# A change to a kernel

A Trainium2 kernel in raw Bass. Each change is traced through the code before it is run; then its result is given, and at the end why.

## The inputs

From the reference program:

~~~python
D_MODEL = 1024
BATCH = 1
SEQ = 512
DEPTH = 2
GRID_W = 64
CTX_LEN = 256
HEAD_DIM = 64
NA_HEADS = 4
NA_ROWS = 8
NA_COLS = 16
MLA_HEADS = 4
MLA_Q_LORA = 256
MLA_KV_LORA = 192
MLA_NOPE = 64
MLA_ROPE = 32
MLA_V = 64
SG_GROUPS = 4
SG_CHUNK = 128
SG_WIDTH = 256
GQA_HEADS = 4
GQA_KV_HEADS = 2
N_BRANCH = 4
BRANCH_WIDTH = 256
FFN_DIM = 2816
CONV_WIDTH = 3
Q_BLOCK = 128
ROPE_THETA = 10000.0
EPS = 1e-6
NEG_INF = -1e30
NA_IN = 3 * NA_HEADS * HEAD_DIM
MLA_IN = MLA_Q_LORA + MLA_KV_LORA + MLA_ROPE
SG_IN = 2 * SG_WIDTH
GQA_IN = (GQA_HEADS + 2 * GQA_KV_HEADS) * HEAD_DIM
IN_WIDTH = NA_IN + MLA_IN + SG_IN + GQA_IN
kernel_name = "hybrid_natten_mla_gmlp_gqa_diffusion_block"
~~~

The reference program's inputs, by name, type and shape:

~~~text
x: float32 [1, 512, 1024]
c: float32 [1, 1024]
ctx: float32 [1, 256, 1024]
c_ctx: float32 [1024]
w_ada: float32 [2, 1024, 6144]
b_ada: float32 [2, 6144]
w_in: float32 [2, 1024, 2272]
na_q_norm: float32 [2, 64]
na_k_norm: float32 [2, 64]
na_rpb: float32 [2, 4, 15, 31]
mla_cq_norm: float32 [2, 256]
mla_ckv_norm: float32 [2, 192]
mla_w_uq: float32 [2, 256, 384]
mla_w_ukv: float32 [2, 192, 512]
mla_q_norm: float32 [2, 96]
mla_k_norm: float32 [2, 96]
sg_v_norm: float32 [2, 256]
sg_w_s: float32 [2, 4, 128, 128]
sg_b_s: float32 [2, 4, 128]
gqa_q_norm: float32 [2, 64]
gqa_k_norm: float32 [2, 64]
w_branch: float32 [2, 4, 256, 1024]
w_gate: float32 [2, 4, 1024, 1024]
b_gate: float32 [2, 4, 1024]
w_out: float32 [2, 1024, 1024]
w_up: float32 [2, 1024, 5632]
conv_w: float32 [2, 3, 5632]
conv_b: float32 [2, 5632]
w_down: float32 [2, 2816, 1024]
~~~

## The kernel

This version passes the check below. Parts that the changes do not touch are left out, as marked.

~~~python
from contextlib import ExitStack
import concourse.bass as bass
from concourse import mybir
F32 = mybir.dt.float32
F32R = mybir.dt.float32r
ALU = mybir.AluOpType
ACT = mybir.ActivationFunctionType
AX = mybir.AxisListType
P = 128
D = 1024
KT = D // P
SEQ, CTX = 512, 256
T = SEQ + CTX
DEPTH = 2
GRID_W = 64
HD = 64
NHEAD = 4
# ... lines 18 to 20 left out
BW = KT * P
MLA_K = 96
EPS = 1e-6
NAW = 896
# ... lines 25 to 32 left out
N_BLOCKS = DEPTH * B_LAYER
# ... lines 34 to 42 left out
ROT_MLA = [(i // 16) * 16 + (i + 8) % 16 for i in range(32)]
ROT_GQA = [(i + 16) % 32 for i in range(32)]
SIGNALS = """
w_hi w_lo block_done sub_gemm out_half phase_pe phase_act phase_dve
ada_used sq_pass cc_zero sh_sum sh_row sh_tr sh_add scale_acc mod_step silu_c cc_loaded par_loaded rope_loaded const_loaded sg_loaded bias_loaded mask_loaded mask_step
# ... lines 48 to 54 stand in the diff
class Base:
    def __init__(self):
        self.v = {}
    def __getitem__(self, name):
        return self.v.get(name, 0)
# ... lines 60 to 62 left out
def width(l):
    return T if l < DEPTH - 1 else SEQ
def mod_tiles(l):
    return (ADA_T, 2) if l < DEPTH - 1 else (ADA_T - ADA_1, 1)
# ... lines 67 to 72 left out
class Unit:
    def __init__(self, kind, pair, heads, q0, keys, table):
        self.kind, self.pair, self.heads, self.q0, self.keys, self.table = kind, pair, heads, q0, keys, table
        self.n = sum(n for _, n in keys)
        self.groups = [(a, min(a + 4, 2 * self.n // P)) for a in range(0, 2 * self.n // P, 4)]
        self.stores = 2 if kind == "gs" else 1
# ... lines 79 to 83 left out
def units(l):
    out = []
    for kind in ("mla", "gs", "na"):
        for p, heads in enumerate(((0, 3), (1, 2)) if kind == "gs" else ((0, 1), (2, 3))):
            for j in range(SEQ // P):
                if kind == "na":
                    k0, n, tc = NA_WIN[j]
                    out.append(Unit(kind, p, heads, j * P, [(SEQ, CTX), (k0, n)], tc))
                else:
                    out.append(Unit(kind, p, heads, j * P, [(0, T)], None))
            if width(l) == T:
                for j in range(CTX // P):
                    out.append(Unit(kind, p, heads, SEQ + j * P, [(SEQ, CTX)], None))
    return out
def units_until(kind, l):
    return max(u for u, x in enumerate(units(l)) if x.kind == kind) + 1
def stores_before(us, u):
    return sum(x.stores for x in us[:u])
# ... lines 102 to 105 left out
def copies_before(us, u, dve):
    return sum(on_dve(x, g) == dve for x in us[:u] for g in range(len(x.groups)))
# ... lines 108 to 130 left out
def items(l):
    w = width(l)
    at = {x.name: t for t, x in enumerate(in_tiles(l))}
# ... lines 134 to 155 left out
def last_item(its, t):
    return max(i for i, x in enumerate(its) if any(src[0] == t for src in x.src))
def in_counts(l):
    its = items(l)
    n_rope = sum(i.rope is not None for i in its)
    return dict(sq=len(in_tiles(l)), sq_pair=sum(len(i.src) == 2 for i in its), ss=len(its), y0=len(its), y_sq=len(its), newton=2 * len(its),
                in_raw=len(in_tiles(l)), in_zn=sum(i.z for i in its), in_hi=4, in_lo=4, rope_shuf=n_rope,
                rope_step=3 * n_rope, kr_copy=3, sub_gemm=3, nv_copy=4, nv_tr=2, nv_store=2, tok_copy=3, sg_u=2, sg_act=1,
                sg_sq=width(l) // P, sg_y0=1, sg_step=4, sg_vn=width(l) // P, sg_mix=2, sg_add=2, sg_o=2, sg_hi=2,
                sg_lo=2)
def att_counts(l):
# ... lines 167 to 173 stand in the diff
                norm_lo=2 * KT)
def first_norm_counts():
    return dict(sq=KT, y0=1, y_sq=1, newton=2, norm_u=2 * KT, norm_hi=2 * KT, norm_lo=2 * KT)
FIRST_LOADS = (("scale", 0), ("scale", 1), ("x", 0), ("scale", 2), ("x", 1), ("scale", 3), ("x", 2), ("scale", 4),
               ("x", 3), ("scale", 5), ("scale", 6), ("scale", 7), ("shift", 0), ("w", 0), ("shift", 1), ("w", 1),
               ("shift", 2), ("shift", 3), ("shift", 4), ("shift", 5), ("shift", 6), ("shift", 7))
SHIFT_BATCHES = ((0, 2), (2, 4), (4, 8))
def shift_batch(j):
    return next(b for b, (j0, j1) in enumerate(SHIFT_BATCHES) if j < j1)
# ... lines 183 to 189 left out
def hybrid_backbone_kernel(nc, x_in, cc_in, cb_in, w_ada, w_mod, w_all, par, sg_gain, sg_ws, sg_bs, bias_na, mask_na,
                           adab_in, mats_in, rope_in, out):
    x_spill = nc.dram_tensor("x_spill", (P, KT * T), F32, kind="Internal").ap()
    es = ExitStack()
    with es:
# ... lines 195 to 198 left out
        XY = sb("XY", [P, KT * T])
        H_hi, H_lo = sb("H_hi", [P, KT, T], F32R), sb("H_lo", [P, KT, T], F32R)
        f_at = -(-nc.sbuf_base // 32) * 32
        F_hi, F_lo = sb("F_hi", [P, KT, T], F32R), sb("F_lo", [P, KT, T], F32R)
# ... lines 203 to 205 left out
        RA = sb("RA", [P, 7680])
        TM = sb("TM", [P, 5, T])
        PAR, MOD = sb("PAR", [P, N_PAR]), sb("MOD", [P, 2, ADA_T + ADA_1])
        CC, ADAB = sb("CC", [P, KT, 2]), sb("ADAB", [P, DEPTH * ADA_T])
        SGX = sb("SGX", [P, 1024])
# ... lines 211 to 214 left out
        X3 = XY[:, :].rearrange("p (k t) -> p k t", k=KT)
        TAB = XY[:, 0:NHEAD * NAW].rearrange("p (h n) -> p h n", h=NHEAD)
        SGG, MASK = SGX[:, 0:256], SGX[:, 0:NAW]
        SGW = SGX[:, 256:768].rearrange("p (h n) -> p h n", h=NHEAD)
        SGB = SGX[:, 768:1024].rearrange("p (h n) -> p h n", h=2)
# ... lines 220 to 226 stand in the diff
        SH_ROW = [TT[:, P * i:P * i + P] for i in range(2)]
        CCZ = TT[:, 2 * P:2 * P + 32 * KT].rearrange("p (k m) -> p k m", k=KT)
        SH_SUM = TT[:, 5 * P:5 * P + 2]
        Y0, RT = [XY[:, 3840:3840 + T], XY[:, 5376:5376 + T]], XY[:, 3840 + T:3840 + 2 * T]
        RAW = [TM[:, 2, :], TM[:, 3, :], XY[:, 2 * T:3 * T], XY[:, 3 * T:4 * T]]
        NVF = [XY[:, T * i:T * (i + 1)] for i in range(2)]
        MV = XY[:, 0:2 * T].rearrange("p (a b) -> p a b", a=6)
        SU = XY[:, 2 * T:4 * T].rearrange("p (a b) -> p a b", a=2)
        SGO = XY[:, 3072:3072 + T]
# ... lines 236 to 249 left out
        CB = [RA[:, 6656:6656 + BW], RA[:, 5632:5632 + BW]]
# ... lines 251 to 265 left out
        def f_store(f, ft, r0, r1, q0, kind):
            if kind == "na" and q0 < SEQ:
# ... lines 268 to 274 left out
        def f_pairs(f, unit, o):
            kind = unit.kind
            if kind == "gs":
                spots = [(HD * (h % 2), HD * (h % 2) + HD, 6 + h // 2) for h in unit.heads]
            else:
                spots = [(0, P, (2 if kind == "mla" else 0) + unit.pair)]
            return [(f_store(f, ft, r0, r1, unit.q0, kind), o_part(o, r0, r1, unit.q0, kind)) for r0, r1, ft in spots]
# ... lines 282 to 303 left out
        S = {n: sem(n) for n in SIGNALS}
# ... lines 305 to 309 left out
        cb_loaded = [sem("cb_loaded_latent"), sem("cb_loaded_context")]
        cb_first = [sem("cb_first_latent"), sem("cb_first_context")]
        block = es.enter_context(nc.Block())
        def wait(eng, name, value):
            if not isinstance(value, int) or value > 0:
                eng.wait_ge(S[name], value)
        def first(i):
            return isinstance(i, int) and i == 0
        def begin(eng, n, *others):
            for o in others:
                wait(eng, "phase_" + o, n)
# ... lines 321 to 330 left out
        def _(sp):
# ... lines 332 to 337 left out
            for c in range(2):
                sp.dma_start(CB[c], cb_in[c]).then_inc(cb_first[c], 16)
            for what, j in FIRST_LOADS:
# ... lines 341 to 344 left out
                elif what == "x":
                    k = 2 * T * j
                    sp.dma_start(XY[:, k:k + 2 * T], x_in[:, k:k + 2 * T]).then_inc(x_loaded[j], 16)
                else:
                    sp.dma_start(W_st[:, j, :], w_all[IN_BLOCKS[j]]).then_inc(w_loaded[j], 16)
            for l in range(DEPTH):
# ... lines 351 to 354 left out
                for v, stored in enumerate(MERGE_HEAD):
# ... lines 356 to 362 left out
            last = KT * (DEPTH * len(GROUPS) - 1) + 2 * (DEPTH - 1)
# ... lines 364 to 368 left out
        def _(pool):
            done_rope = [0]
            def rotate(l):
                tt = nc.gpsimd.tensor_tensor
                for it in items(l):
                    if it.rope is None:
                        continue
                    n = 3 * done_rope[0]
                    done_rope[0] += 1
                    pool.wait_ge(S["rope_shuf"], done_rope[0])
                    dl, s = rope_operands(it)
                    r0, r1 = (64, 96) if it.rope else it.rows
                    tt(s, s, ROPE[r0:r1, it.rope + 1, :], ALU.mult).then_inc(S["rope_step"], 1)
                    tt(dl, dl, ROPE[r0:r1, it.rope, :], ALU.mult).then_inc(S["rope_step"], 1)
                    pool.wait_ge(S["rope_step"], n + 2)
                    tt(dl, dl, s, ALU.add).then_inc(S["rope_step"], 1)
# ... lines 385 to 392 left out
                    for q in range(2):
                        pool.wait_ge(S["mod_acc"], i * (2 * streams) + (2 * ADA_T * l + streams * (q - 1)))
                        load_mod(q, i * 2 + (ADA_1 + ADA_T * l + q))
            pool.dma_start(ADAB[:, :], adab_in).then_inc(S["adab_loaded"], 16)
            pool.dma_start(MT[:, :, :], mats_in).then_inc(S["const_loaded"], 16)
# ... lines 398 to 404 stand in the diff
                wait(pool, "sg_lo", 2 * l)
                pool.dma_start(SGG, sg_gain[l]).then_inc(S["sg_loaded"], 16)
                pool.dma_start(SGW[:, :, :], sg_ws[l]).then_inc(S["sg_loaded"], 16)
                pool.dma_start(SGB[:, :, :], sg_bs[l]).then_inc(S["sg_loaded"], 16)
                if l:
                    pool.wait_ge(S["down_add"], KT * len(GROUPS) + 2)
                    pool.dma_start(PAR[:, :], par[l]).then_inc(S["par_loaded"], 16)
                    pool.dma_start(x_spill, XY[:, :]).then_inc(S["x_spilled"], 16)
                if l:
                    pool.wait_ge(S["x_spilled"], 16)
                wait(pool, "phase_pe", p0 + PH_IN)
                for f in (F_hi, F_lo):
                    nc.gpsimd.memset(f[HD:P, 3, :].bitcast(F32), 0.0).then_inc(S["f_zero"], 1)
# ... lines 418 to 438 stand in the diff
                w = width(l)
                for k0, k1, signal in ((0, 4, "x_head"), (4, KT - 1, "x_reloaded"), (KT - 1, KT, "x_reloaded")):
                    pool.wait_ge(S["y_lo"], KT * l + k1)
                    pool.dma_start(X3[:, k0:k1, 0:w], x3[:, k0:k1, 0:w]).then_inc(S[signal], 16)
                begin(pool, p0 + PH_MERGE + 1, "act", "dve")
        @block.tensor
        def _(pe):
# ... lines 446 to 453 left out
            def gemm(pi, w, slot, terms):
                n = len(terms)
                for s0, sn in segs(w)[::-1] if pi % 2 else segs(w):
                    for k, (c, r, m, hi, lo) in enumerate(terms):
                        for q, (x, y) in enumerate(((W_hi, hi), (W_hi, lo), (W_lo, hi))):
# ... lines 459 to 461 left out
            def gemm_k(pi, w, slot, k, n, hi, lo):
                for s0, sn in segs(w):
                    for q, (x, y) in enumerate(((W_hi, hi), (W_hi, lo), (W_lo, hi))):
# ... lines 465 to 467 left out
            def two_early_tiles(w, b, p):
                n_hi, n_lo = base["norm_hi"] - 2 * KT, base["norm_lo"] - 2 * KT
                for h, (s0, sn) in enumerate(halves(w)):
# ... lines 471 to 492 left out
            def shift_rows(j):
                pe.wait_ge(shift_loaded[j], 16)
                wait(pe, "sh_row", j - 1)
# ... lines 496 to 500 left out
            def shift_columns(j):
# ... lines 502 to 504 left out
                wait(pe, "sh_add", 2 * (b - 1))
# ... lines 506 to 549 left out
            def statistic(its, i):
                it = its[i]
                tile, _, _, mat = it.src[0]
# ... lines 553 to 556 left out
                wait(pe, "newton", base["newton"] + 2 * i - 1 if i else 0)
# ... lines 558 to 561 left out
            def in_stage(l, ph):
# ... lines 563 to 571 left out
                def part(pi, w, slot, terms, k0, k1):
                    for k in range(k0, k1):
                        c, r, m, hi, lo = terms[k]
# ... lines 575 to 695 left out
            def attention(l):
# ... lines 697 to 702 left out
                def scores(u):
                    wait(pe, "s_exp", base["s_exp"] + 2 * (u - 1) if u >= 2 else 0)
# ... lines 705 to 710 left out
                    else:
                        for c in range(0, n, 256):
                            if c == 512:
                                crossed[0] += 1
                                pe.wait_ge(S["s_cross"], crossed[0])
                            for i in range(2):
                                ins = chunk(u, i, c, min(256, n - c))
                                if c == 0 and i == 1 and n > 512:
                                    ins.then_inc(S["s_cross"], 1)
                    ins.then_inc(S["scores"], 1)
                def my_bank(*turn):
                    t = turns.index(turn)
                    if t >= 2:
                        what, u, g = turns[t - 2]
                        if what == "out":
                            pe.wait_ge(S["s_out"], base["s_out"] + u + 1)
                        else:
                            dve = on_dve(us[u], g)
                            n = copies_before(us, u, dve) + sum(on_dve(us[u], x) == dve for x in range(g + 1))
                            pe.wait_ge(S["s_pu" if dve else "s_pt"], base["s_pu" if dve else "s_pt"] + n)
                    return bank(6 + t % 2)
                def transposes(u, g):
                    first, stop = us[u].groups[g]
                    nk = us[u].n // P
                    pe.wait_ge(S["s_exp"], base["s_exp"] + 2 * u + (2 if stop > nk else 1))
# ... lines 736 to 740 left out
                    ins.then_inc(S["s_tr"], 1)
                def values(u):
                    b = my_bank("out", u, 0)
                    wait(pe, "s_pt", base["s_pt"] + copies_before(us, u + 1, False))
                    wait(pe, "s_pu", base["s_pu"] + copies_before(us, u + 1, True))
                    pe.wait_ge(S["s_rinv"], base["s_rinv"] + u + 1)
                    nk = us[u].n // P
                    for t in range(nk):
                        kt = us[u].column(P * t)[0] // P
                        for i, h in enumerate(us[u].heads):
                            _, _, v, c = operands(us[u].kind, h)
# ... lines 752 to 754 left out
                    for i, h in enumerate(us[u].heads):
# ... lines 756 to 758 left out
                    ins.then_inc(S["s_pv"], 1)
                pe.wait_ge(S["in_zn"], base["in_zn"] + z_after(items(l), 99))
                pe.wait_ge(S["rope_step"], base["rope_step"] + 3 * sum(x.rope is not None for x in items(l)))
                pe.wait_ge(S["kr_copy"], base["kr_copy"] + 3)
                pe.wait_ge(S["tok_copy"], base["tok_copy"] + 3)
                scores(0)
                pe.wait_ge(S["sg_add"], base["sg_add"] + 1)
                scores(1)
                pe.wait_ge(S["sg_add"], base["sg_add"] + 2)
                for u in range(len(us)):
                    for g in range(len(us[u].groups)):
                        if g == min(2, len(us[u].groups) - 1) and u + 2 < len(us):
                            scores(u + 2)
# ... lines 772 to 777 left out
            def merge(l, ph):
                w, b0 = width(l), done[0]
                def branches(i, u, b):
                    have_block(i * 10 + b)
                    for r in range(NBR):
                        wait(pe, "br_copy", i * 8 + (base["br_copy"] + NBR * u + r - 1))
                        gemm(2 + r % 2, w, b % 2, f_terms([256 * r, 256 * r + P], 2 * r)).then_inc(
                            S["sub_gemm" if r < NBR - 1 else "block_done"], 1)
                def gate(i, u, r, b):
                    have_block(i * 10 + b)
                    wait(pe, "gate_sig", i * 8 + (base["gate_sig"] + NBR * u + r - 1))
                    gemm(r % 2, w, b % 2, H_TERMS).then_inc(S["block_done"], 1)
                def body(i, _):
                    for u in range(2):
                        b = b0 + (NBR + 1) * u
                        if first(i) and u == 0:
                            for r in range(2):
                                gate(i, u, r, b + r)
                            begin(pe, ph, "act", "dve")
                            branches(i, u, b + 2)
                            for r in range(2, NBR):
                                gate(i, u, r, b + r + 1)
                            continue
                        branches(i, u, b)
                        for r in range(NBR):
                            gate(i, u, r, b + r + 1)
# ... lines 804 to 806 left out
            def out_tiles(w, k_tiles, free, made, pair_read, tail=False):
                b0 = done[0]
                def some(t, k0, k1):
                    have_block(b0 + t)
                    for k in range(k0, k1):
                        pe.wait_ge(S[made], base[made] - k_tiles + k + 1)
                        ins = gemm_k(t, w, (b0 + t) % 2, k, k_tiles, F_hi, F_lo)
# ... lines 814 to 820 left out
                def body(i, _):
                    for u in range(2):
# ... lines 823 to 825 left out
                        wait(pe, free, i * 2 + (base[free] + u - 1))
# ... lines 827 to 833 left out
                for h, (s0, sn) in enumerate(halves(w)):
                    for t in (KT - 2, KT - 1):
# ... lines 836 to 838 left out
                        for k in range(k_tiles):
                            for q, (x, y) in enumerate(((W_hi, F_hi), (W_hi, F_lo), (W_lo, F_hi))):
# ... lines 841 to 848 left out
            def ffn(l):
                w = width(l)
                for g, n in enumerate(GROUPS):
# ... lines 852 to 854 left out
                    def body(i, _):
                        for u in range(4):
# ... lines 857 to 859 left out
                            wait(pe, "up_conv", i * 4 + (base["up_conv"] + u - 3))
# ... lines 861 to 886 left out
        def _(act):
# ... lines 888 to 898 left out
            def square_of_x(k):
                act.wait_ge(x_loaded[k // 2], 16)
                wait(act, "sq_pass", k - 1)
                op(SQ[k % 2], X3[:, k, :], ACT.Square).then_inc(S["sq"], 1)
            def shift_row(j):
                act.wait_ge(S["ada_used"], j + 1)
                wait(act, "sh_tr", j - 1)
# ... lines 906 to 944 left out
            def in_stage(l, ph):
                begin(act, ph, "pe", "dve")
                wait(act, "x_spilled", 16 * l)
# ... lines 948 to 962 left out
                later = behind_root = None
                for what, t in events():
# ... lines 965 to 980 left out
                    if what == "gemm":
# ... lines 982 to 1006 left out
                        if later is not None:
                            compressed_hi(later)
                            later = None
                        if x.name == "gq1":
                            act.wait_ge(S["rope_step"], base["rope_step"] + 3)
# ... lines 1012 to 1018 left out
                    wait(act, "newton", base["newton"] + 2 * (t - 1) if t >= 2 else 0)
# ... lines 1020 to 1025 left out
                    if it.to == "cq" and l:
                        later = t
# ... lines 1028 to 1061 left out
            def attention(l):
                us, turns, w = units(l), bank_turns(units(l)), width(l)
                def exp(u, i):
                    n, e = us[u].n, 2 * (u % 2) + i
                    act.wait_ge(S["s_max"], base["s_max"] + u + 1)
                    if u >= 2:
                        act.wait_ge(S["s_tr"], base["s_tr"] + groups_before(us, u - 1))
# ... lines 1069 to 1076 stand in the diff
                    act.wait_ge(S["s_tr"], base["s_tr"] + groups_before(us, u) + g + 1)
                    wait(act, "s_pv", base["s_pv"] + u - 1 if u >= 2 else 0)
                    op(PT[u % 2][:, P * first:P * stop], bank(6 + turns.index(("tr", u, g)) % 2)[:, 0:P * (stop - first)],
                       ACT.Copy).then_inc(S["s_pt"], 1)
                exp(0, 0)
                exp(0, 1)
                for u in range(len(us)):
# ... lines 1084 to 1090 left out
                    later = us[u].kind != "na"
                    if u >= 2 and not later:
# ... lines 1093 to 1095 left out
                    if u >= 2 and later:
# ... lines 1097 to 1103 left out
                    if u == 0:
                        for g in range(2):
                            act.wait_ge(S["sg_o"], base["sg_o"] + g + 1)
                            op(F_hi[:, 4 + g, 0:w], SU[:, g, 0:w], ACT.Copy).then_inc(S["sg_hi"], 1)
# ... lines 1108 to 1113 left out
            def merge(l, ph):
                begin(act, ph, "pe", "dve")
                w, b0 = width(l), done[0]
                def silu_c(c):
                    act.wait_ge(cb_loaded[c], 16 * (1 + l * (c == 0)))
                    op(CB[c], CB[c], ACT.Silu).then_inc(S["cb_silu"], 1)
                silu_c(0)
                def split_y(k):
                    act.wait_ge(S["gate_add"], base["gate_add"] + 3 * (k + 1))
                    op(F_hi[:, k, 0:w], X3[:, k, 0:w], ACT.Copy).then_inc(S["y_hi"], 1)
                def copies(i, u, b):
                    for r in range(NBR):
# ... lines 1126 to 1129 left out
                        wait(act, "gate_mul", i * 8 + (base["gate_mul"] + NBR * (u - 1) + r + 1)
                             if not first(i) or u else 0)
                        op(BR[:, r, 0:w], pair(2 + r % 2, w), ACT.Copy).then_inc(S["br_copy"], 1)
                def sigmoid(i, u, r, b, split_behind=False):
# ... lines 1134 to 1137 left out
                    wait(act, "gate_mul", i * 8 + (base["gate_mul"] + NBR * u + r - 1)
# ... lines 1139 to 1166 left out
            def out_tiles(w, name, last_phase=False, tail=None, reloads=0):
                b0 = done[0]
                def body(i, final):
                    for u in range(2):
# ... lines 1171 to 1173 left out
                        if tail is not None:
                            act.wait_ge(S[name], i * 2 + (base[name] + u + 1))
                            wait(act, "sq_sum", 0 if first(i) else i * 2 + (base["sq_sum"] + u - 1))
                            op(SQ[u][:, 0:w], XY[:, bass.ds(i * (2 * T) + u * T, w)], ACT.Square).then_inc(S["sq"], 1)
# ... lines 1178 to 1210 left out
            def ffn(l, ph):
                w = width(l)
                for g, n in enumerate(GROUPS):
                    begin(act, ph + 2 * g, "pe", "dve")
                    b0, t0 = done[0], sum(GROUPS[:g])
                    def body(i, _):
                        for u in range(4):
                            used(i, 4, b0 + u)
                            s, gate = u // 2, u % 2
                            wait(act, "up_lo", i * 2 + (base["up_lo"] + s - 1) if not first(i) else 0)
# ... lines 1221 to 1242 left out
            for c in range(2):
                act.wait_ge(cb_first[c], 16)
                op(CB[c], CB[c], ACT.Silu).then_inc(S["cb_silu"], 1)
# ... lines 1246 to 1262 left out
        def _(dve):
            base = Base()
            done = [0]
            def tt(o, a, b, f):
                return nc.vector.tensor_tensor(o, a, b, f)
            def stt(o, a, s, b, f0, f1):
                return nc.vector.scalar_tensor_tensor(o, a, s, b, f0, f1)
            def sub(o, a, hi):
                return tt(o, a, hi.bitcast(F32), ALU.subtract)
            def split_lo(slot, n_hi):
                dve.wait_ge(S["w_hi"], n_hi)
                sub(W_lo[:, slot, :], W_st[:, slot, :], W_hi[:, slot, :]).then_inc(S["w_lo"], 1)
# ... lines 1275 to 1278 left out
            def newton(r0, r1, w, n, ss, y, t):
# ... lines 1280 to 1283 left out
                stt(t, m, EPS, t, ALU.add, ALU.mult).then_inc(S["newton"], 1)
                dve.wait_ge(S["newton"], b + 1)
                stt(t, t, -3.0, y, ALU.add, ALU.mult).then_inc(S["newton"], 1)
                dve.wait_ge(S["newton"], b + 2)
            n_mod = [0]
            def one_plus_scale(c):
                m = MOD[:, :, c:c + KT]
                nc.vector.tensor_scalar(m, m, 1.0, -0.5, ALU.add, ALU.mult).then_inc(S["mod_step"], 1)
# ... lines 1292 to 1321 left out
            def shifts(b):
# ... lines 1323 to 1325 left out
                for c in range(2):
                    m = MOD[:, c, SH1 + j0:SH1 + j1]
                    tt(m, v[:, c, :], ADAB[:, SH1 + j0:SH1 + j1], ALU.add).then_inc(S["sh_add"], 1)
                dve.wait_ge(S["sh_add"], 2 * b + 2)
            def root(w, h):
# ... lines 1331 to 1335 left out
                stt(t, m, EPS, t, ALU.add, ALU.mult).then_inc(S["newton"], 1)
                dve.wait_ge(S["newton"], b + 1)
                stt(t, t, -3.0, y, ALU.add, ALU.mult).then_inc(S["newton"], 1)
                dve.wait_ge(S["newton"], b + 2)
            def product(w, h, k, sc):
# ... lines 1341 to 1343 left out
                stt(NU[k % 3][:, s0:s0 + sn], X3[:, k, s0:s0 + sn], MOD[:, stream(s0), sc + k:sc + k + 1],
                    NRT[:, s0:s0 + sn], ALU.mult, ALU.mult).then_inc(S["norm_u"], 1)
            def low(w, h, k, sh):
                s0, sn = halves(w)[h]
                dve.wait_ge(S["norm_hi"], base["norm_hi"] + KT * h + k + 1)
                stt(H_lo[:, k, s0:s0 + sn], NU[k % 3][:, s0:s0 + sn], MOD[:, stream(s0), sh + k:sh + k + 1],
                    H_hi[:, k, s0:s0 + sn].bitcast(F32), ALU.add, ALU.subtract).then_inc(S["norm_lo"], 1)
            def first_norm():
# ... lines 1352 to 1354 left out
                nc.vector.tensor_reduce(SH_SUM, MT[:, M_ID, :].rearrange("p (g m) -> p m g", g=4)[:, 0:2, :], AX.X,
                                        ALU.add).then_inc(S["sh_sum"], 1)
# ... lines 1357 to 1361 left out
                stt(NRT, m, EPS, NRT, ALU.add, ALU.mult).then_inc(S["newton"], 1)
                dve.wait_ge(S["newton"], 1)
                stt(NRT, NRT, -3.0, NY0, ALU.add, ALU.mult).then_inc(S["newton"], 1)
# ... lines 1365 to 1367 left out
                def product(k):
                    wait(dve, "norm_lo", 2 * (k - 2))
# ... lines 1370 to 1373 left out
                def low(k):
                    for h, (s0, sn) in enumerate(halves(T)):
                        dve.wait_ge(S["norm_hi"], 2 * k + h + 1)
                        stt(H_lo[:, k, s0:s0 + sn], NU[k % 3][:, s0:s0 + sn],
                            MOD[:, stream(s0), SH1 + k:SH1 + k + 1], H_hi[:, k, s0:s0 + sn].bitcast(F32),
                            ALU.add, ALU.subtract).then_inc(S["norm_lo"], 1)
# ... lines 1380 to 1397 left out
            def in_stage(l, ph):
# ... lines 1399 to 1401 left out
                def compressed_lo(i):
                    nonlocal n_lo
                    for tile, s0, s1, _ in its[i].src:
                        n_lo += 1
                        dve.wait_ge(S["in_hi"], base["in_hi"] + n_lo)
                        sub(F_lo[s0:s1, 1 + n_lo, 0:its[i].w], RAW[tile % 4][s0:s1, 0:its[i].w],
                            F_hi[s0:s1, 1 + n_lo, 0:its[i].w]).then_inc(S["in_lo"], 1)
                def pair_of_squares(t):
                    for it in its:
                        if len(it.src) == 2 and it.src[1][0] == t:
# ... lines 1412 to 1414 left out
                            tt(s, s, SQ[t % 2][0:r, 0:n], ALU.add).then_inc(S["sq_pair"], 1)
                order, later = events(), None
# ... lines 1417 to 1421 left out
                for what, t in order:
# ... lines 1423 to 1429 left out
                    if what == "gemm":
# ... lines 1431 to 1433 left out
                        if later is not None:
                            compressed_lo(later)
                            later = None
# ... lines 1437 to 1440 left out
                    for q, (tile, s0, s1, _) in enumerate(it.src):
# ... lines 1442 to 1447 left out
                        elif it.to in ("nq", "nk"):
                            stt(colmajor(d[:, 0:SEQ]), rowmajor(src[r0:r1, 0:SEQ]), gain, rowmajor(RT[r0:r1, 0:SEQ]),
                                ALU.mult, ALU.mult).then_inc(S["in_zn"], 1)
# ... lines 1451 to 1454 left out
                        elif it.to == "mk":
                            for h in range(2):
                                e0, e1 = HD * h, HD * (h + 1)
                                stt(MK[it.idx + h][0:HD, :], src[e0:e1, 0:T], PAR[e0:e1, it.gain:it.gain + 1],
                                    RT[e0:e1, 0:T], ALU.mult, ALU.mult).then_inc(S["in_zn"], 1)
# ... lines 1460 to 1464 left out
                    if it.to == "cq" and l:
                        later = t
                    elif it.to in ("cq", "ckv"):
                        compressed_lo(t)
                    if it.rope is not None:
                        dve.wait_ge(S["in_zn"], base["in_zn"] + z)
                        dl, s = rope_operands(it)
                        wait(dve, "rope_step", base["rope_step"] + 3 * n_rope)
# ... lines 1473 to 1492 left out
                for g in range(2):
# ... lines 1494 to 1499 left out
                    wait(dve, "sg_o", base["sg_o"] + g)
                    tt(o.rearrange("p (n q) -> p n q", q=P), pair(3 * g, w).rearrange("p (n q) -> p n q", q=P),
                       SGB[:, g:g + 1, :].to_broadcast([P, n_ch, P]), ALU.add).then_inc(S["sg_add"], 1)
                    dve.wait_ge(S["sg_add"], base["sg_add"] + g + 1)
                    tt(u, o, u, ALU.mult).then_inc(S["sg_o"], 1)
                done[0] = b0 + B_IN
            def attention(l):
                us, turns, w, n_tab = units(l), bank_turns(units(l)), width(l), [0]
                def maximum(u):
                    x, e = us[u], 2 * (u % 2)
                    dve.wait_ge(S["scores"], base["scores"] + u + 1)
                    if x.table is None:
                        nc.vector.tensor_reduce(SM[:, 32 + e:34 + e], score_set(u, x.n), AX.X, ALU.max, negate=True
                                                ).then_inc(S["s_max"], 1)
                        return
                    dve.wait_ge(S["mask_step"], NHEAD * l + max(x.heads) + 1)
                    m = x.keys[1][1]
                    nc.vector.tensor_reduce(SM[:, 48:50], score_set(u, CTX), AX.X, ALU.max).then_inc(S["s_top"], 1)
                    n_tab[0] += 1
                    dve.wait_ge(S["s_top"], base["s_top"] + n_tab[0])
                    for i, h in enumerate(x.heads):
                        s = score_set(u, x.n)[:, i, CTX:CTX + m]
                        nc.vector.tensor_tensor_reduce(s, TAB[:, h, x.table:x.table + m], s, 1.0, SM[:, 48 + i:49 + i],
                                                       ALU.add, ALU.max, SM[:, 50 + i:51 + i]).then_inc(S["s_tab"], 1)
                    dve.wait_ge(S["s_tab"], base["s_tab"] + 2 * n_tab[0])
                    nc.vector.tensor_scalar_mul(SM[:, 32 + e:34 + e], SM[:, 50:52], -1.0).then_inc(S["s_max"], 1)
                def copy_pt(u, g):
                    first, stop = us[u].groups[g]
                    dve.wait_ge(S["s_tr"], base["s_tr"] + groups_before(us, u) + g + 1)
                    wait(dve, "s_pv", base["s_pv"] + u - 1 if u >= 2 else 0)
                    nc.vector.tensor_copy(PT[u % 2][:, P * first:P * stop],
                                          bank(6 + turns.index(("tr", u, g)) % 2)[:, 0:P * (stop - first)]
                                          ).then_inc(S["s_pu"], 1)
                def inverse(u):
                    e = 2 * (u % 2)
                    dve.wait_ge(S["s_exp"], base["s_exp"] + 2 * u + 2)
                    wait(dve, "s_pv", base["s_pv"] + u - 1 if u >= 2 else 0)
                    nc.vector.reciprocal(SM[:, 44 + e:46 + e], SM[:, 40 + e:42 + e]).then_inc(S["s_rinv"], 1)
# ... lines 1538 to 1565 stand in the diff
                        for g in range(2):
                            dve.wait_ge(S["sg_hi"], base["sg_hi"] + g + 1)
# ... lines 1568 to 1576 stand in the diff
                begin(dve, ph, "pe", "act")
                w, b0 = width(l), done[0]
                n_mod_tiles, streams = mod_tiles(l)
                per = 2 * n_mod_tiles // KT
                def mod_tile(i, s):
                    dve.wait_ge(mod_loaded[s % 2], i * (8 * per) + (8 * ADA_T * l + 16 * (s // 2 + 1)))
                    for c in range(streams):
                        if first(i) and s == 0:
                            dve.wait_ge(S["cb_silu"], 2 * l + c + 3)
                        wait(dve, "mod_acc", i * (per * streams) + (2 * ADA_T * l + streams * s + c))
                        if s == 0:
                            wait(dve, "mod_fold", i * streams + KT * l)
                        k = per * c + s
                        nc.vector.tensor_tensor_reduce(MOD_P, MOD_W[s % 2], CB[c], 1.0, 0.0, ALU.mult, ALU.add,
                                                       MOD_ACC[:, k:k + 1]).then_inc(S["mod_acc"], 1)
                def fold(i):
                    dve.wait_ge(S["mod_acc"], i * (per * streams) + (2 * ADA_T * l + streams * per))
                    for c in range(streams):
                        tt(MOD[:, c, bass.ds(i * per + ADA_1, per)], MOD_ACC[:, per * c:per * (c + 1)],
                           ADAB[:, bass.ds(i * per + (ADA_T * l + ADA_1), per)], ALU.add).then_inc(S["mod_fold"], 1)
                def split_y(k):
                    dve.wait_ge(S["y_hi"], base["y_hi"] + k + 1)
                    sub(F_lo[:, k, 0:w], X3[:, k, 0:w], F_hi[:, k, 0:w]).then_inc(S["y_lo"], 1)
                def body(i, last):
                    for u in range(2):
                        b = b0 + (NBR + 1) * u
                        y = XY[:, bass.ds(i * (2 * T) + u * T, w)]
# ... lines 1604 to 1608 left out
                        for r in range(NBR):
# ... lines 1610 to 1615 left out
                            tt(t, SIG[:, r % 2, 0:w], BR[:, r, 0:w], ALU.mult).then_inc(S["gate_mul"], 1)
                            if r:
# ... lines 1618 to 1620 left out
                                tt(y, y, t, ALU.add).then_inc(S["gate_add"], 1)
# ... lines 1622 to 1637 left out
            def out_tiles(w, gate, name, last_phase=False, tail=None, reloads=0):
                b0 = done[0]
                def body(i, final):
                    for u in range(2):
# ... lines 1642 to 1654 left out
                        if tail is not None and u == 0 and not first(i):
                            dve.wait_ge(S["sq"], i * 2 + (base["sq"] + 1))
                            dve.wait_ge(S["sq_sum"], i * 2 + (base["sq_sum"] - 1))
                            tt(TT[:, 0:w], TT[:, 0:w], SQ[0][:, 0:w], ALU.add).then_inc(S["sq_sum"], 1)
                        if tail is not None and u == 1:
                            dve.wait_ge(S["sq"], i * 2 + (base["sq"] + 2))
                            if first(i):
                                tt(TT[:, 0:w], SQ[0][:, 0:w], SQ[1][:, 0:w], ALU.add).then_inc(S["sq_sum"], 1)
                            else:
                                dve.wait_ge(S["sq_sum"], i * 2 + base["sq_sum"])
                                tt(TT[:, 0:w], TT[:, 0:w], SQ[1][:, 0:w], ALU.add).then_inc(S["sq_sum"], 1)
# ... lines 1666 to 1683 left out
                def seventh_square(h):
# ... lines 1685 to 1687 left out
                    tt(TT[:, s0:s0 + sn], TT[:, s0:s0 + sn], SQ[0][:, s0:s0 + sn], ALU.add).then_inc(S["sq_sum"], 1)
# ... lines 1689 to 1715 left out
            def ffn(l, ph):
                w = width(l)
                taps = 2 * len(segs(w)) - 1
                for g, n in enumerate(GROUPS):
                    begin(dve, ph + 2 * g, "pe", "act")
                    b0, t0 = done[0], sum(GROUPS[:g])
                    def body(i, _):
                        for u in range(4):
# ... lines 1724 to 1740 left out
                            if gate:
                                dve.wait_ge(S["up_conv"], i * 4 + (base["up_conv"] + u + 1))
                                dve.wait_ge(S["up_act"], i * 2 + (base["up_act"] + s + 1))
                                tt(UA[:, s, 0:w], UA[:, s, 0:w], UG[:, s, 0:w], ALU.mult).then_inc(S["up_mul"], 1)
# ... lines 1745 to 1748 left out
                                sub(fl, UA[:, s, 0:w], fh).then_inc(S["up_lo"], 1)
# ... lines 1750 to 1777 left out
def kernel(**inputs):
# ... lines 1779 to 1795 left out
    cb_in = np.stack([np.tile(a["c"], (P, 1)), np.tile(a["c_ctx"], (P, 1))])
# ... lines 1797 to 1808 left out
    mask_na = np.concatenate([m for _, m in wins], 1)
# ... lines 1810 to 1875 left out
    arrays = dict(x_in=x_in, cc_in=cc_in, cb_in=cb_in, w_ada=w_ada, w_mod=w_mod, w_all=np.stack(blocks), par=np.stack(pars),
                  sg_gain=np.stack(sgg), sg_ws=np.stack(sgw), sg_bs=np.stack(sgb), bias_na=np.stack(bias),
                  mask_na=mask_na, adab_in=adab_in, mats_in=mats.transpose(1, 0, 2), rope_in=rope)
# ... lines 1879 to 1887 left out
~~~

## The check

Each version is built for the chip and then run in the instruction-level simulator with its race detector on. The run must end, and the outputs must be finite and agree with the reference within bounds. A version can fail by a data race, a semaphore race, a deadlock, NaN or inf, wrong values, a read of memory that it has not written, or a refusal by the build. The simulator fills memory that was never written with NaN and refuses most reads of bytes that still belong to an earlier tile.

## Change 1, to the kernel above

~~~diff
--- before.py
+++ after.py
@@ -48,7 +48,7 @@
 adab_loaded eps_set cb_silu mod_acc mod_fold sq_sum x_head x_reloaded x_spilled out_stored
 sq sq_pair ss y0 newton f_zero norm_u norm_hi norm_lo
 in_raw y_sq in_zn in_hi in_lo rope_shuf rope_step kr_copy nv_copy nv_tr nv_store tok_copy
-scores s_cross s_tab s_top s_max s_exp s_rinv s_tr s_pt s_pu s_pv s_out s_mul s_hi s_lo
+scores s_cross s_tab s_top s_max s_exp s_rinv s_tr s_pt s_pu s_pv s_row s_out s_hi s_lo
 sg_u sg_act sg_sq sg_y0 sg_step sg_vn sg_mix sg_add sg_o sg_hi sg_lo
 br_copy gate_sig gate_mul gate_add y_hi y_lo out_add
 up_lin up_tap up_conv up_act up_mul up_hi up_lo down_add""".split()
@@ -167,7 +167,7 @@
     us = units(l)
     n, g, tables = len(us), groups_before(us, len(us)), sum(x.table is not None for x in us)
     return dict(scores=n, s_max=n, s_exp=2 * n, s_rinv=n, s_tr=g, s_pt=copies_before(us, n, False),
-                s_pu=copies_before(us, n, True), s_pv=n, s_out=n, s_mul=n, s_hi=stores_before(us, n),
+                s_pu=copies_before(us, n, True), s_pv=n, s_row=n, s_out=n, s_hi=stores_before(us, n),
                 s_lo=stores_before(us, n), s_tab=2 * tables, s_top=tables)
 def norm_counts():
     return dict(sq=KT + 2, sq_sum=KT - 1, out_half=2, ss=2, y0=2, y_sq=2, newton=4, norm_u=2 * KT, norm_hi=2 * KT,
@@ -220,7 +220,8 @@
         TMA = TM[:, :, :].rearrange("p a t -> p (a t)")
         PB = [[XY[:, 3840 + T * i:3840 + T * (i + 1)] for i in range(2)], [XY[:, 5376:5376 + T], TM[:, 4, :]]]
         PT = [TMA[:, 2 * T * i:2 * T * (i + 1)] for i in range(2)]
-        OUT, OUT_R = XY[:, 3584:3840], XY[:, 3712:3840]
+        OUT = [XY[:, 3584 + P * i:3584 + P * (i + 1)] for i in range(2)]
+        ROW = SGX[:, NAW:NAW + P]
         SQ, TT = [TM[:, 0, :], TM[:, 1, :]], TM[:, 4, :]
         NY0, NRT = TM[:, 2, :], TM[:, 3, :]
         NU = [SQ[0], SQ[1], NY0]
@@ -398,7 +399,7 @@
             pool.dma_start(PAR[:, :], par[0]).then_inc(S["par_loaded"], 16)
             pool.wait_ge(S["scale_acc"], 2 * KT)
             pool.dma_start(ROPE[:, :, :], rope_in).then_inc(S["rope_loaded"], 16)
-            units_done = 0
+            units_done = stores_done = 0
             for l in range(DEPTH):
                 p0 = PHASES * l
                 wait(pool, "mask_step", NHEAD * l)
@@ -418,21 +419,36 @@
                 begin(pool, p0 + PH_NORM1 + 1, "act", "dve")
                 pool.wait_ge(S["rope_loaded"], 16)
                 rotate(l)
-                pool.wait_ge(S["sg_lo"], 2 * (l + 1))
-                pool.wait_ge(S["s_pv"], units_done + units_until("mla", l))
-                pool.dma_start(TAB, bias_na[l]).then_inc(S["bias_loaded"], 16)
-                pool.dma_start(MASK, mask_na).then_inc(S["mask_loaded"], 16)
-                pool.wait_ge(S["bias_loaded"], 16 * (l + 1))
-                pool.wait_ge(S["mask_loaded"], 16 * (l + 1))
-                for h in range(NHEAD):
-                    if l == DEPTH - 1:
-                        pool.wait_ge(S["scores"], units_done + units_until("gs", l) - 2 + h)
-                    nc.gpsimd.tensor_tensor(TAB[:, h, :], TAB[:, h, :], MASK, ALU.add).then_inc(S["mask_step"], 1)
-                pool.wait_ge(S["s_pv"], units_done + units_until("gs", l))
-                pool.dma_start(CB[0], cb_in[0]).then_inc(cb_loaded[0], 16)
-                if l < DEPTH - 1:
-                    pool.dma_start(CB[1], cb_in[1]).then_inc(cb_loaded[1], 16)
-                units_done += len(units(l))
+                us = units(l)
+                def store_lo(u):
+                    pool.wait_ge(S["s_hi"], stores_done + stores_before(us, u + 1))
+                    for n, ((lo, x), (hi, _)) in enumerate(zip(f_pairs(F_lo, us[u], OUT[u % 2]),
+                                                               f_pairs(F_hi, us[u], OUT[u % 2]))):
+                        wait(pool, "s_lo", stores_done + stores_before(us, u) + n)
+                        nc.gpsimd.tensor_tensor(lo, x, hi.bitcast(F32), ALU.subtract).then_inc(S["s_lo"], 1)
+                pool.wait_ge(S["rope_step"], 3 * done_rope[0])
+                last_mla, last_gs = units_until("mla", l) - 1, units_until("gs", l) - 1
+                for u in range(len(us)):
+                    store_lo(u)
+                    if u == last_mla - 1:
+                        pool.wait_ge(S["sg_lo"], 2 * (l + 1))
+                        pool.wait_ge(S["s_pv"], units_done + last_mla + 1)
+                        pool.dma_start(TAB, bias_na[l]).then_inc(S["bias_loaded"], 16)
+                        pool.dma_start(MASK, mask_na).then_inc(S["mask_loaded"], 16)
+                    h = u - last_mla - 2
+                    if 0 <= h < NHEAD:
+                        pool.wait_ge(S["bias_loaded"], 16 * (l + 1))
+                        pool.wait_ge(S["mask_loaded"], 16 * (l + 1))
+                        pool.wait_ge(S["s_lo"], stores_done + stores_before(us, u + 1))
+                        nc.gpsimd.tensor_tensor(TAB[:, h, :], TAB[:, h, :], MASK, ALU.add).then_inc(S["mask_step"], 1)
+                        pool.wait_ge(S["mask_step"], NHEAD * l + h + 1)
+                    if u == last_gs:
+                        pool.wait_ge(S["s_pv"], units_done + last_gs + 1)
+                        pool.dma_start(CB[0], cb_in[0]).then_inc(cb_loaded[0], 16)
+                        if l < DEPTH - 1:
+                            pool.dma_start(CB[1], cb_in[1]).then_inc(cb_loaded[1], 16)
+                units_done += len(us)
+                stores_done += stores_before(us, len(us))
                 begin(pool, p0 + PH_MERGE, "pe", "act", "dve")
                 modulation(l)
                 x3 = (x_in if l == 0 else x_spill).rearrange("p (k t) -> p k t", k=KT)
@@ -1069,8 +1085,8 @@
                     op(PB[u % 2][i][:, 0:n], score_set(u, n)[:, i, :], ACT.Exp, bias=SM[:, 32 + e:33 + e],
                        accum_out=SM[:, 40 + e:41 + e]).then_inc(S["s_exp"], 1)
                 def store_hi(u):
-                    act.wait_ge(S["s_mul"], base["s_mul"] + u + 1)
-                    for o, x in f_pairs(F_hi, us[u], OUT[:, 0:P]):
+                    act.wait_ge(S["s_out"], base["s_out"] + u + 1)
+                    for o, x in f_pairs(F_hi, us[u], OUT[u % 2]):
                         op(o, x, ACT.Copy).then_inc(S["s_hi"], 1)
                 def copy_pt(u, g):
                     first, stop = us[u].groups[g]
@@ -1538,28 +1554,19 @@
                 def scaled(u):
                     b = bank(6 + turns.index(("out", u, 0)) % 2)
                     dve.wait_ge(S["s_pv"], base["s_pv"] + u + 1)
-                    wait(dve, "s_lo", base["s_lo"] + stores_before(us, u))
-                    nc.vector.tensor_copy(OUT, b[:, 0:2 * P]).then_inc(S["s_out"], 1)
-                    dve.wait_ge(S["s_out"], base["s_out"] + u + 1)
-                    tt(OUT[:, 0:P], OUT[:, 0:P], OUT_R, ALU.mult).then_inc(S["s_mul"], 1)
-                def store_lo(u):
-                    dve.wait_ge(S["s_hi"], base["s_hi"] + stores_before(us, u + 1))
-                    for (lo, x), (hi, _) in zip(f_pairs(F_lo, us[u], OUT[:, 0:P]),
-                                                f_pairs(F_hi, us[u], OUT[:, 0:P])):
-                        sub(lo, x, hi).then_inc(S["s_lo"], 1)
+                    wait(dve, "s_out", base["s_out"] + u)
+                    nc.vector.tensor_copy(ROW, b[:, P:2 * P]).then_inc(S["s_row"], 1)
+                    wait(dve, "s_lo", base["s_lo"] + stores_before(us, u - 1) if u >= 2 else 0)
+                    dve.wait_ge(S["s_row"], base["s_row"] + u + 1)
+                    tt(OUT[u % 2], b[:, 0:P], ROW, ALU.mult).then_inc(S["s_out"], 1)
                 maximum(0)
                 maximum(1)
                 for u in range(len(us)):
                     inverse(u)
                     if len(us[u].groups) > 1 and on_dve(us[u], 1):
                         copy_pt(u, 1)
-                    later = us[u].kind != "na"
-                    if u >= 2 and not later:
-                        store_lo(u - 2)
                     if u + 2 < len(us):
                         maximum(u + 2)
-                    if u >= 2 and later:
-                        store_lo(u - 2)
                     if u:
                         scaled(u - 1)
                     if u == 0:
@@ -1568,9 +1575,7 @@
                             sub(F_lo[:, 4 + g, 0:w], SU[:, g, 0:w], F_hi[:, 4 + g, 0:w]).then_inc(S["sg_lo"], 1)
                         used(0, 0, done[0] - 2)
                         used(0, 0, done[0] - 1)
-                store_lo(len(us) - 2)
                 scaled(len(us) - 1)
-                store_lo(len(us) - 1)
                 base.advance(**in_counts(l))
                 base.advance(**att_counts(l))
             def merge(l, ph):
~~~

### Trace

1. The hunks in order.
- Signals: `s_mul` goes, `s_row` comes; `s_out` changes its producer.
- `att_counts`: `s_row=n` replaces `s_mul=n`.
- Buffers: `OUT` becomes two 128-column slots, XY 3584–3711 and 3712–3839; `OUT_R` goes; `ROW` is SGX 896–1023.
- Pool setup: a counter `stores_done`.
- Pool attention: `store_lo` runs here as `nc.gpsimd.tensor_tensor`; the TAB/MASK loads, mask adds and CB loads are placed between units; the `scores` wait in the last layer goes.
- ACT `store_hi`: waits `s_out`, reads `OUT[u % 2]`.
- DVE: `scaled` copies the factor to `ROW`, then multiplies from PSUM; all `store_lo` calls leave DVE.

2. Are the new addresses free? TAB covers XY 0–3583 (4 × 896), `PB` starts at 3840, so both `OUT` slots fit between. `SGO` is XY 3072–3839 and overlaps them. DVE runs `scaled(0)` at u = 1, after its u = 0 waits on `sg_hi` up to 2, and ACT raised those after `sg_o` reached 2. The multiplies that raise `sg_o` are therefore complete before `OUT[0]` is written.

3. Does `ROW` hit SGX data in use? MASK ends at column 896; `ROW` starts there and ends at 1024. It overlaps `SGB` (768–1023), last read by the `sg_add` instructions, and DVE waits `S["sg_add"]` at `g + 1` after each. For layer 1, `SGB` is reloaded by Pool only after layer 0's `begin(pool, p0 + PH_MERGE, "pe", "act", "dve")`, which comes after every `scaled`. That reuse is ordered.

4. `scaled` by hand. u = 0: `s_pv` 1, copy PSUM columns 128–255 to `ROW`, `s_row` 1; after the wait, multiply PSUM columns 0–127 by `ROW`, `s_out` 1. u = 1: waits `s_out` 1, so `ROW` has been read. u = 2: waits `s_lo` ≥ stores of unit 0, so `OUT[0]` is free of Pool; Pool waited for `s_hi` of unit 0 first, so ACT is finished too. The multiply has one PSUM input, which satisfies the Trainium skill's PSUM rule. PE's `my_bank` waits `s_out` at `u + 1`, now raised by the last reader of the bank, so the bank is not reused early.

5. Is Pool's subtract legal? Its operands are F_lo, OUT and F_hi, all in SBUF; GpSimd lacks PSUM. It waits `s_hi` up to `stores_before(us, u + 1)`, so hi is written, and transitively `s_out`, so OUT is written. `hi.bitcast(F32)` is the same form that `sub` used. For gs, two stores give two `s_lo` increments, and `wait(..., + n)` serialises them.

6. Could Pool and DVE wait on each other? For layer 0, each kind has 12 units: `last_mla` = 11, `last_gs` = 23. At u = 10 Pool waits `s_pv` for unit 11. `scaled(11)` needs `s_lo` through unit 9, already issued by then, and PE's bank turns need `scaled` of earlier units only. Mask head h is added at u = 13 + h, so heads 0–3 are done by u = 16. DVE first needs `mask_step` 2 in `maximum(24)`, issued in iteration 22. In layer 1, 8 units per kind: `last_mla` = 7, masks at 9–12, first na unit 16. No cycle appears; the removed `scores` wait guarded no bytes that the printed mask adds touch.

7. TAB load: it still waits `sg_lo` 2(l+1) and `s_pv` through the last mla unit, as before, so SU and the mla units are finished. `bias_loaded` and `mask_loaded` are awaited before each add. The CB loads keep their `s_pv` wait for `last_gs`.

8. What did the removed DVE blocks carry away? Formerly DVE ended attention with `store_lo(len(us) - 2)`, `scaled`, `store_lo(len(us) - 1)`, so every `store_lo` write to F_lo came on DVE before its phase ended. Now DVE ends with `scaled(len(us) - 1)`. With 36 units in layer 0, `scaled(35)` waits `s_lo` ≥ base + `stores_before(us, 34)`, which covers units 0–33 only. The subtracts for units 34 and 35 on Pool are covered by nothing DVE waits for.

9. Who reads those bytes next? Units 34 and 35 are na, pair 1, context, and `f_pairs` gives spot `0 + unit.pair` = tile 1, so Pool writes F_lo tile 1. In PE `merge`, two gates are issued, then `begin(pe, ph, "act", "dve")`, then `branches(i, u, b + 2)`. With r = 0 that runs `gemm(... f_terms([256 * r, 256 * r + P], 2 * r))`, starting at F tile 0 with two tiles, and `gemm` includes the term `(W_hi, lo)`. It therefore reads F_lo tile 1.

10. Does anything put Pool before that read? The phase names are `phase_pe phase_act phase_dve`; no Pool phase exists. ACT's attention owes `store_hi(35)`, which raises the `s_hi` that Pool itself is waiting for; at that moment Pool's subtract can only start. `have_block` and the `br_copy` wait (base − 1 at r = 0) concern weights and the copied branch outputs. `cb_loaded` comes from a DMA issued at unit 23, before units 34 and 35. Pool's `begin(pool, PH_MERGE, ...)` makes Pool wait for others, not others for Pool. `mod_loaded` follows Pool's stores, but DVE waits on it inside merge, after PE has been released for `branches`. Engines run independently unless a semaphore orders them, as the Trainium skill's architecture overview states.

11. Left-out lines: the end of PE's attention, `have_block`, the SP weight loads and the phase signalling are not visible. No PE hunk adds a wait on `s_lo`, and the printed merge code has none. In layer 1 there are 24 units; the final two, 22 and 23, have the same gap.

12. Weighing: buffers, counts and mask scheduling close. The open place is F_lo tile 1: Pool's last one or two subtracts and PE's first branch GEMM in layer 0's merge have no ordering between them, since `phase_act` and `phase_dve` no longer imply `s_lo`. Wrong values could follow from stale low parts, but here the unordered write and read is likely met first by the race detector. The forecast is a data race on F_lo between Pool and PE.

Verdict before the run: it fails with a data race (chance of passing: 8 in 100).

### Result

The version failed with a data race.

~~~text
RaceCondition: Single-core race (core 0)
READ(F_lo) without proper synchronization with prior op WRITE(F_lo) which is Pool instruction #93, but this READ is only synchronized with Pool instructions through #92.
Prior Instruction I-534 :  PL TensorTensor wait:S[s_lo]>=46 out=[dt.float32r@F_lo_set+1280:[[6144, 128], [1, 128]]] in=[dt.float32@XY_set+3584:[[6144, 128], [1, 128]], dt.float32@F_hi_set+1280:[[6144, 128], [1, 128]]] op=AluOpType.subtract  update:S[s_lo]++1
Current Instruction I-3418 :  PE Matmult out=[dt.float32@PS_set+2560:[[4096, 128], [1, 256]]] in=[dt.float32r@F_lo_set+1280:[[6144, 128], [1, 256]], dt.float32r@W_hi_set+1152:[[2048, 128], [1, 128]]] start_tensor_calc=False stop_tensor_calc=False tile_size=(128, 128) tile_position=(0, 0) 
~~~

## Trying a fix

Steps 8 to 10 found this. Pool #93 waits `s_lo` 46, so it is unit 34's subtract; F_lo+1280 is tile 1's context, which PE reads synchronized through #92 only. DVE must await all `s_lo` before ending attention: both ACT and PE await `phase_dve` in merge.

~~~diff
--- before.py
+++ after.py
@@ -1577,4 +1577,5 @@
                         used(0, 0, done[0] - 1)
                 scaled(len(us) - 1)
+                dve.wait_ge(S["s_lo"], base["s_lo"] + stores_before(us, len(us)))
                 base.advance(**in_counts(l))
                 base.advance(**att_counts(l))
~~~

In layer 0 the wait asks for 48, which covers units 34 and 35; the same line covers layer 1. The last `scaled` is issued before it, so ACT can store hi and Pool can finish: no cycle. The repair rests on `phase_dve` being raised after attention, in lines left out but likely so. A hidden fault in the moved mask adds or the new buffers is the remaining risk. Chance of passing: 85 in 100.

The patched version passed the check.

The passing run confirms that DVE's wait gives PE the missing order; the patched version was not run on a chip. It cures the fault. The try's "DVE must await" is too strong: a wait on PE for the same count of `s_lo`, before `branches`, would also order the reported read. The patch gives up an overlap: DVE cannot end attention, and ACT and PE cannot pass `begin`, until Pool's last subtracts are done. That `phase_dve` is raised behind this wait was guessed from left-out lines. The placement serves both layers; no other printed place needs mending.

## Why change 1 failed

The deciding rule comes from the code: a phase wait orders only the named engines and what those engines waited for. Before change 1, DVE itself ran the last `store_lo`, so PE's wait for `phase_dve` covered those writes.

A chip is exposed too: the Trainium skill's architecture overview says engines are independent and unsynchronized access to the same memory is a real hazard. How often stale low parts would be read there was not tried.

The trace in hindsight. The forecast was right. Steps 8 and 9 decided it, and both hold. Step 10 rests partly on left-out lines for `have_block`; step 11 says so, and the failing run settles that nothing there supplied the order. Step 2's account of the `SGO` accesses also leans on an unprinted definition of `o`.

The patched version's pass supports what steps 2 to 7 conclude, on the simulator only. Step 11's same gap for units 22 and 23 in layer 1 was not reported, since the failing run stopped earlier; the added wait stands in the shared attention code and covers both layers.

To carry over. When the last writes of a buffer move to another engine, check that each reader is ordered after that engine's last write, by its own wait or through an engine that waited for it, as DVE does in the patch. A slot-reuse wait that lags two units does not cover the last two.
